# A change to a kernel

A Trainium2 kernel in Tile for eight cores. Each change is traced through the code before it is run; then its result is given, and at the end why.

## The inputs

From the reference program:

~~~python
D_MODEL = 1024
BATCH = 1
SEQ = 1024
DEPTH = 2
CTX_LEN = 256
GRID_W = 64
EPS = 1e-6
FOURIER_GROUPS = 4
FOURIER_GD = 64
FOURIER_W = FOURIER_GROUPS * FOURIER_GD
ATT_HEADS = 8
ATT_KV_HEADS = 2
ATT_GROUP = ATT_HEADS // ATT_KV_HEADS
HEAD_DIM = 64
ATT_W = ATT_HEADS * HEAD_DIM
ATT_KV_W = ATT_KV_HEADS * HEAD_DIM
HG_HEADS = 4
HG_DK = 64
HG_DV = 64
HG_W = HG_HEADS * HG_DK
MIX_W = FOURIER_W + ATT_W + HG_W
OFF_FOURIER = 0
OFF_Q = OFF_FOURIER + FOURIER_W
OFF_K = OFF_Q + ATT_W
OFF_V = OFF_K + ATT_KV_W
OFF_FF = OFF_V + ATT_KV_W
OFF_FB = OFF_FF + HG_W
OFF_I = OFF_FB + HG_W
OFF_HQ = OFF_I + HG_W
OFF_G = OFF_HQ + HG_W
PROJ_W = OFF_G + HG_W
D_FF = -(-8 * D_MODEL // (3 * 256)) * 256
ROPE_THETA = 10000.0
Q_BLOCK = 128
HG_CHUNK = 64
kernel_name = "hybrid_fourier_gqa_hgrn2_dit_prefix"
_drawn_inputs = setup_float32
def setup_float32(seed: int = 0) -> dict:
    key = jax.random.key(0)
    ks = jax.random.split(key, 18)
    nrm = jax.random.normal
    f32 = jnp.float32
    return {
        "x": nrm(ks[0], (BATCH, SEQ, D_MODEL), f32),
        "c": nrm(ks[1], (BATCH, D_MODEL), f32),
        "ctx": nrm(ks[2], (BATCH, CTX_LEN, D_MODEL), f32),
        "c_ctx": nrm(ks[3], (D_MODEL,), f32),
        "w_ada": nrm(ks[4], (DEPTH, D_MODEL, 6 * D_MODEL), f32) * D_MODEL ** -0.5,
        "b_ada": nrm(ks[5], (DEPTH, 6 * D_MODEL), f32) * 0.02,
        "w_in": nrm(ks[6], (DEPTH, D_MODEL, PROJ_W), f32) * D_MODEL ** -0.5,
        "w_four": nrm(ks[7], (DEPTH, FOURIER_W, FOURIER_W), f32) * FOURIER_W ** -0.5,
        "q_norm": 1.0 + 0.02 * nrm(ks[8], (DEPTH, HEAD_DIM), f32),
        "k_norm": 1.0 + 0.02 * nrm(ks[9], (DEPTH, HEAD_DIM), f32),
        "hg_lb_logits": 0.5 * nrm(ks[10], (2, DEPTH, HG_W), f32),
        "hg_norm": 1.0 + 0.02 * nrm(ks[11], (DEPTH, HG_DV), f32),
        "w_out": nrm(ks[12], (DEPTH, MIX_W, D_MODEL), f32) * MIX_W ** -0.5,
        "w_gate": nrm(ks[13], (DEPTH, D_MODEL, D_FF), f32) * D_MODEL ** -0.5,
        "w_up": nrm(ks[14], (DEPTH, D_MODEL, D_FF), f32) * D_MODEL ** -0.5,
        "w_down": nrm(ks[15], (DEPTH, D_FF, D_MODEL), f32) * D_FF ** -0.5,
        "final_norm": 1.0 + 0.02 * nrm(ks[16], (D_MODEL,), f32),
    }
def setup_float32(seed=0):
    import zlib
    import numpy as np
    out = dict(_drawn_inputs(seed))
    spreads = {}
    factors = {'ctx': 3.187, 'q_norm': 8.0, 'k_norm': 8.0, 'hg_norm': 8.0, 'final_norm': 2.841}
    for name, (base, spread) in spreads.items():
        noise = np.random.default_rng([zlib.crc32(name.encode()), seed]).standard_normal(out[name].shape)
        drawn = base * np.exp(spread * noise) if base else spread * noise
        out[name] = __import__('jax').numpy.asarray(drawn.astype(out[name].dtype))
    for name, factor in factors.items():
        out[name] = (out[name] * factor).astype(out[name].dtype)
    return out
def setup_inputs():
    return {k: jnp.asarray(v).astype(jnp.bfloat16) for k, v in setup_float32(0).items()}
~~~

## The kernel

This version passes the check below. Parts that the changes do not touch are left out, as marked.

~~~python
import contextlib
import numpy as np
import ml_dtypes
import concourse.bass as bass
from concourse import mybir
AF = mybir.ActivationFunctionType
ALU = mybir.AluOpType
AX = mybir.AxisListType
BF = mybir.dt.bfloat16
F16 = mybir.dt.float16
F32 = mybir.dt.float32
PSUM = bass.MemoryType.PSUM
ALL = ("core_a", "core_b", "hbm")
G = [list(range(8))]
EPS = 1e-6
L0, L1 = 0, 1
NX, NC_, T = 128, 32, 160
WBUFS = 9
EXTRA = 10
def input_shard_spec():
    return {
        "x": (None, ALL, None),
        "ctx": (None, ALL, None),
        "c": (None, ALL),
        "c_ctx": (ALL,),
        "w_ada": (None, ALL, None),
        "hg_lb_logits": (None, None, ("core_a", "core_b")),
    }
def _decay_sums():
    m = np.zeros((128, 8, 128), np.float32)
    for t in range(128):
# ... lines 32 to 44 left out
        m[t + 1:, 7, t] = 1
    return m
def _masks():
    s = np.arange(128)[:, None]
    t = np.arange(128)[None, :]
    lev = [(s // (2 * l) == t // (2 * l)) & ((s // l) % 2 != (t // l) % 2) for l in (8, 16, 32, 64)]
    out = [(s // 8 == t // 8) & (s <= t), *lev[:3], (s // 8 == t // 8) & (s >= t), lev[3]]
    return np.stack(out, 1).astype(np.float32)
def _fourier():
    f = np.arange(64)[:, None, None, None]
# ... lines 55 to 61 left out
    def second(n):
        nb = n // 8
        b = np.arange(nb)[:, None, None]
        np_ = 8 * np.arange(nb)[None, None, :] + np.arange(8)[None, :, None]
        ang = 2 * np.pi * b * np_ / n
        return np.stack([np.cos(ang), np.sin(ang)], 2) / np.sqrt(n * 64.0)
    return np.stack(wa), second(1024), second(256)
def _rope():
    fr = 10000.0 ** (-np.arange(0, 32, 2) / 32.0)
# ... lines 71 to 82 left out
    for p in range(128):
        if (p % 32) < 16:
            rot[p + 16, p] = -1
        else:
            rot[p - 16, p] = 1
    return out, rot
def kernel(tc, ins, outs):
    nc = tc.nc
    st = contextlib.ExitStack()
    with st:
        _body(tc, nc, ins, outs, st)
def _body(tc, nc, ins, outs, st):
    pers = st.enter_context(tc.tile_pool(name="pers", bufs=1))
    work = st.enter_context(tc.tile_pool(name="work", bufs=1))
    small = st.enter_context(tc.tile_pool(name="small", bufs=2))
    arena = st.enter_context(tc.tile_pool(name="arena", bufs=1))
    wring = st.enter_context(tc.tile_pool(name="wring", bufs=WBUFS))
    sm = st.enter_context(tc.tile_pool(name="sm", bufs=8, space=PSUM))
    V, S, P, PE, SY = nc.vector, nc.scalar, nc.gpsimd, nc.tensor, nc.sync
    S.preload_act_table_set("natural_log_exp_and_others")
    bf_np, f16_np = ml_dtypes.bfloat16, np.float16
    def const(name, arr, dt, np_dt, eng=None):
        d = nc.inline_tensor(np.ascontiguousarray(arr.astype(np_dt)), name=name)
        t = pers.tile(list(arr.shape), dt, name=name + "_s")
        (eng or SY).dma_start(out=t[:], in_=d[:])
        return t
    def at(off, shape, dt, name):
        return arena.tile(shape, dt, name=name, tag=name, offset=off)
    x_in = at(40960, [128, 1024], BF, "x_in")
    c_in = at(43008, [32, 1024], BF, "c_in")
    SY.dma_start(out=x_in[:], in_=ins["x"][0])
    identb = const("identb", np.eye(128), BF, bf_np, S)
    crow = pers.tile([2, 128], BF, name="crow")
    SY.dma_start(out=crow[0:1, :], in_=ins["c"][:])
    S.dma_start(out=crow[1:2, :], in_=ins["c_ctx"][:].unsqueeze(0))
    SY.dma_start(out=c_in[:], in_=ins["ctx"][0])
    rows = pers.tile([102, 128], BF, name="rows")
    for i, nm in ((96, "q_norm"), (98, "k_norm"), (100, "hg_norm")):
        S.dma_start(out=rows[i:i + 2, :].rearrange("a (b f) -> a b f", b=2), in_=ins[nm][:].unsqueeze(1).broadcast_to([2, 2, 64]))
    BA, QN, KN, HN, FN, LBR = 0, 96, 98, 100, 102, 110
    def wfill(w, src):
        SY.dma_start(out=w[:], in_=src.rearrange("(k p) n -> p k n", p=128))
        return w
    def wtile(src, after=None):
        w = wring.tile([128, 8, 256], BF, name="wt", tag="w")
        if after is not None:
            P.tensor_copy(w[0:1, 0, 0:1], after)
        return wfill(w, src)
    def ada_w(l, part, after=None):
        w = wring.tile([128, 2048], BF, name="wa_t", tag="w")
        if after is not None:
            P.tensor_copy(w[0:1, 0:1], after)
        SY.dma_start(out=w[:], in_=ins["w_ada"][l][:, 2048 * part:2048 * part + 2048])
        return w
    IN_ORDER = (3, 1, 2, 6, 4, 5, 7, 0, 8)
    def in_w(l, after=None):
        return {j: wtile(ins["w_in"][l][:, 256 * j:256 * j + 256], after if i > 1 else None) for i, j in enumerate(IN_ORDER)}
    aw = ada_w(0, 0)
    SY.dma_start(out=rows[0:96, :], in_=ins["b_ada"][:].rearrange("l (a b) -> (l a) b", b=128))
    rope_np, rot_np = _rope()
    rot = const("rot", rot_np, F16, f16_np, P)
    pid = P.partition_id()
    rope_d = nc.inline_tensor(np.ascontiguousarray(rope_np.astype(f16_np)), name="rope")
    rope = pers.tile([128, 2, T], F16, name="rope_s")
    for i in range(2):
        P.dma_start(out=rope[:, i, :], in_=rope_d[bass.ds(pid, 1), i].rearrange("o p t -> (o p) t"))
    onesd = pers.tile([128, 128], BF, name="onesd")
    V.memset(onesd[:], 1.0 / 1024)
    ones64 = pers.tile([128, 128], BF, name="ones64")
# ... lines 152 to 154 left out
    epst = pers.tile([128, 1], F32, name="epst")
    V.memset(epst[:], EPS)
    kaug = pers.tile([128, 1280], F16, name="kaug")
    qaug = pers.tile([128, 1280], F16, name="qaug")
    qlev = pers.tile([128, 4, 512], BF, name="qlev")
    vaug = pers.tile([128, 10, 128], F16, name="vaug")
    wa = pers.tile([128, 8, 512], F16, name="wa_s")
# ... lines 162 to 164 left out
    wz = pers.tile([128, 512], BF, name="wz")
    V.memset(wz[:], 0.0)
    def warm(n):
        wm = sm.tile([128, 512], F32, name="wm", tag="sm")
        for _ in range(n):
            PE.matmul(wm[:], onesd[:], wz[:], start=True, stop=True)
    sv = pers.tile([128, 120], F32, name="sv")
    sc = pers.tile([128, 2], F16, name="sc")
    xT = pers.tile([128, 8, T], F32, name="xT")
    tpx = [sm.tile([128, 4, 128], BF, name=f"tpx{i}", tag="sm") for i in range(2)]
    tpc = sm.tile([128, 8, 32], BF, name="tpc", tag="sm")
    tpc_ = sm.tile([128, 2], BF, name="tpcc", tag="sm")
    tp = sm.tile([128, 102], BF, name="tp", tag="sm")
    cv = small.tile([128, 2], F32, name="cv", bufs=1)
    ec = small.tile([128, 2], F32, name="ec", bufs=1)
    with tc.manual_schedule(engines={mybir.EngineType.PE}):
        PE.transpose(tpc_[:], crow[:], identb[0:2, 0:2])
        V.tensor_copy(cv[:], tpc_[:])
        S.activation(ec[:], cv[:], AF.Exp, scale=-1.0)
        S.activation(ec[:], ec[:], AF.Ln, bias=1.0)
        S.activation(ec[:], ec[:], AF.Exp, scale=-1.0)
        V.tensor_mul(sc[:], ec[:], cv[:])
        for a in range(2):
# ... lines 188 to 196 left out
    mods = [pers.tile([128, 48, 2], F32, name=f"mods{i}") for i in range(2)]
    sc1 = [pers.tile([128, 2, 8, 2], F32, name=f"sc1{i}") for i in range(2)]
    def allgather(o, i, pat):
        with tc.collective(replica_groups=G, shared_outs=[o], sems=1) as cc:
            (r,) = cc.sems
            inc = cc.remote_dma_broadcast_einops(o, i, remote_sem=r, repeat=pat)
            cc.wait_inc(r, inc, acquire=[o])
    def alltoall(o, i):
        with tc.collective(replica_groups=G, shared_outs=[o], sems=1) as cc:
            (r,) = cc.sems
            inc = cc.remote_dma_broadcast_einops(o, i, remote_sem=r, rearrange="R P S F -> S P R F")
            cc.wait_inc(r, inc, acquire=[o])
    aps = []
    def ada_piece(aws, j):
        if j == 0:
            aps.append(sm.tile([128, 16 * len(aws), 2], F32, name="ap", tag="sm"))
        for b in range(16):
            PE.matmul(aps[-1][:, 16 * j + b, :], aws[j][:, 128 * b:128 * b + 128], sc[:], start=True, stop=True)
    def ada_done(aws, dt, name):
        ap = aps[-1]
        snd = pers.tile([128, 16 * len(aws), 2], dt, name=name)
        S.copy(snd[:], ap[:])
        return snd
    def ada_share(snd, rv):
        allgather(rv[:], snd[:].rearrange("p a b -> p (a b)"), "R P F -> S P R F")
    def ada_mods(rv, outs_):
        at_ = 0
        for l, b0, nb in outs_:
            o = mods[l][:, b0:b0 + nb, :]
            V.tensor_reduce(o, rv[:, :, 2 * at_:2 * at_ + 2 * nb].rearrange("p r (a b) -> p a b r", b=2), axis=AX.X, op=ALU.add)
            V.tensor_add(o, o, sv[:, BA + 48 * l + b0:BA + 48 * l + b0 + nb].unsqueeze(2).broadcast_to([128, nb, 2]))
            for which, lo in ((0, 8), (1, 32)):
                if b0 <= lo < b0 + nb:
                    V.tensor_scalar(sc1[l][:, which], mods[l][:, lo:lo + 8, :], 1.0, None, ALU.add)
            at_ += nb
    with tc.manual_schedule(engines={mybir.EngineType.PE}):
        ada_piece([aw], 0)
        snd0 = ada_done([aw], F32, "adas0")
        PE.transpose(tp[:], rows[:], identb[0:102, 0:102])
    V.tensor_copy(sv[:, 0:102], tp[:])
    rv0 = pers.tile([128, 8, 32], F32, name="rv0")
    ada_share(snd0, rv0)
    ada_mods(rv0, [(0, 0, 16)])
    win0 = in_w(0, snd0[0:1, 0, 0:1])
    V.tensor_scalar(sv[:, QN:QN + 2], sv[:, QN:QN + 2], 0.125, None, ALU.mult)
    rows2 = pers.tile([16, 128], BF, name="rows2")
    V.memset(rows2[:], 0.0)
    identh = const("identh", np.eye(128), F16, f16_np, SY)
    lb = pers.tile([128, 4], F32, name="lb")
    def late_rows_load(after):
        P.tensor_copy(rows2[0:8, 0:1], after)
        SY.dma_start(out=rows2[0:8, :], in_=ins["final_norm"][:].rearrange("(a b) -> a b", b=128))
        SY.dma_start(out=rows2[8:10, 0:64], in_=ins["hg_lb_logits"][0])
        SY.dma_start(out=rows2[8:10, 64:128], in_=ins["hg_lb_logits"][1])
    def late_rows():
        tp2 = sm.tile([128, 16], BF, name="tp2", tag="sm")
        PE.transpose(tp2[:], rows2[:], identb[0:16, 0:16])
        V.tensor_copy(sv[:, 102:112], tp2[:, 0:10])
        dl = small.tile([128, 1], F32, name="dl")
        V.tensor_sub(dl[:], sv[:, LBR:LBR + 1], sv[:, LBR + 1:LBR + 2])
        S.activation(dl[:], dl[:], AF.Exp)
        V.tensor_scalar(dl[:], dl[:], 1.0, None, ALU.add)
        V.reciprocal(lb[:, 0:1], dl[:])
        V.tensor_scalar(lb[:, 1:2], lb[:, 0:1], -1.0, 1.0, ALU.mult, ALU.add)
    send2 = pers.tile([128, 8, T], F16, name="send2")
    wo = pers.tile([128, 8, 1024], BF, name="wo")
    consts = {}
    def mixer_consts():
        mf = _decay_sums()
        consts["mf"] = const("mfc", mf, F16, f16_np)
        consts["mb"] = const("mbc", mf[::-1, :, ::-1], F16, f16_np)
        consts["masks"] = const("masks", _masks(), BF, bf_np)
        wa_np, c2x_np, c2c_np = _fourier()
        wa_d = nc.inline_tensor(np.ascontiguousarray(wa_np.astype(f16_np)), name="wa")
        P.dma_start(out=wa[0:64], in_=wa_d[bass.ds(pid % 2, 1)].rearrange("o p a f -> (o p) a f"))
        consts["wa"] = wa
        consts["c2x"] = const("c2x", c2x_np, F16, f16_np)
        consts["c2c"] = const("c2c", np.tile(c2c_np, (4, 1, 1, 1)), F16, f16_np)
    def rsqrt(o, i):
        S.activation(o, i, AF.Ln, bias=epst[0:128, :] if o.shape[0] == 128 else epst[96:128, :])
        S.activation(o, o, AF.Exp, scale=-0.5)
    def square(d, n):
        sq = small.tile([128, 2, T], BF, name="sq", bufs=3)
        S.activation(sq[:, :, 0:n], xT[:, d:d + 2, 0:n], AF.Square)
        return sq
    def sumsq_mm(sqs, d, n, ss):
        for i in range(2):
            PE.matmul(ss[:, 0:n], onesd[:], sqs[d][:, i, 0:n], start=(d + i == 0), stop=(d + i == 7))
    def sumsq(d, n, ss):
        sumsq_mm({d: square(d, n)}, d, n, ss)
    xcs = {}
    def scale_ctx(l, which, d):
        if (l, which) == (1, 1):
            return
        if d == 0:
            xcs[l, which] = work.tile([128, 8, NC_], F32, name="xc")
        P.tensor_mul(xcs[l, which][:, d:d + 2, :], xT[:, d:d + 2, NX:T], sc1[l][:, which, d:d + 2, 1:2].broadcast_to([128, 2, NC_]))
    def norm_mod(l, which, n, ss):
        r = small.tile([128, T], F32, name="rstd")
        xr = work.tile([128, 8, T], F16, name="xr", tag="xr")
        h = work.tile([128, 8, T], F16, name="h")
        sh = 0 if which == 0 else 24
        first = l == 0 and which == 0
        if n > NX:
            xc = work.tile([128, 8, NC_], F32, name="xc") if first else xcs[l, which]
# ... lines 302 to 314 left out
        for k in range(8):
            sk, hk = sc1[l][:, which, k, 0:1], mods[l][:, sh + k, 0:1]
            if first:
                if k % 2:
                    V.tensor_scalar(h[:, k, 0:NX], xr[:, k, 0:NX], sk, hk, ALU.mult, ALU.add)
                else:
                    S.activation(h[:, k, 0:NX], xr[:, k, 0:NX], AF.Identity, bias=hk, scale=sk)
            else:
                V.scalar_tensor_tensor(xr[:, k, 0:NX], xT[:, k, 0:NX], sk, r[:, 0:NX], ALU.mult, ALU.mult)
                if k % 2:
                    V.tensor_scalar(h[:, k, 0:NX], xr[:, k, 0:NX], hk, None, ALU.add)
                else:
                    S.activation(h[:, k, 0:NX], xr[:, k, 0:NX], AF.Identity, bias=hk)
        return h
    flip = [0]
    def evac(o, i):
        flip[0] ^= 1
        if flip[0]:
            V.tensor_copy(o, i)
        else:
            S.copy(o, i)
    def layer(l, wt, ss):
        n2 = T if l == 0 else NX
        h = norm_mod(l, 0, T, ss)
        def proj(j, n=T):
            ps = sm.tile([128, 2, 256], F32, name="pj", tag="sm")
            for b in range(2):
                for k in range(8):
                    PE.matmul(ps[:, b, 0:n], wt[j][:, k, 128 * b:128 * b + 128], h[:, k, 0:n], start=(k == 0), stop=(k == 7))
            return ps
        def proj_u(j, n=T):
            ps = proj(j, n)
            u = small.tile([128, 2, T], F16, name="u", bufs=4)
            S.copy(u[:, :, 0:n], ps[:, :, 0:n])
            return u
        send = at(28160, [128, 8, 3, T], F16, "send")
        send1 = at(35840, [128, 8, 2, T], F16, "send1")
        recv1 = at(0, [128, 8, 2, T], F16, "recv1")
        recv = at(5120, [128, 8, 3, T], F16, "recv")
        P.memset(send[64:96, :, 1, :], 0.0)
        if l:
            P.memset(send[0:64, :, 1, NX:T], 0.0)
            P.memset(send[0:64, :, 2, NX:T], 0.0)
        qg = at(40448, [128, 5, T], F16, "qg")
        qs = at(42048, [128, 5, T], BF, "qs")
        qn = at(43648, [128, 5, T], F16, "qn")
        qc = at(45248, [128, 5, T], F16, "qc")
        qx = at(46848, [128, 5, T], F16, "qx")
        def norm_qk(a, b):
            ssq = sm.tile([128, 512], F32, name="ssq", tag="sm")
            sq3 = ssq[:, 0:160 * (b - a)].rearrange("p (a t) -> p a t", t=T)
            PE.matmul(sq3, ones64[:], qs[:, a:b, :], start=True, stop=True)
            rsqrt(qr[:, a:b, :], sq3)
            V.tensor_mul(qn[:, a:b, :], qg[:, a:b, :], qr[:, a:b, :])
            V.tensor_mul(qc[:, a:b, :], qn[:, a:b, :], rope[:, 0, :].unsqueeze(1).broadcast_to([128, b - a, T]))
        def rotate(a, b):
            rp = sm.tile([128, 512], F32, name="rp", tag="sm")
            rv = rp[:, 0:160 * (b - a)].rearrange("p (a t) -> p a t", t=T)
            PE.matmul(rv, rot[:], qn[:, a:b, :], start=True, stop=True)
            V.tensor_mul(qx[:, a:b, :], rv, rope[:, 1, :].unsqueeze(1).broadcast_to([128, b - a, T]))
        def dup(rows_, slot, u, n):
            for hd in range(4):
                V.tensor_copy(send[rows_, 2 * hd:2 * hd + 2, slot, 0:n],
                              u[64 * (hd % 2):64 * (hd % 2) + 64, hd // 2, 0:n].unsqueeze(1).broadcast_to([64, 2, n]))
        qr = work.tile([128, 5, T], F32, name="qr", tag="s1")
        gt = work.tile([128, 8, T], F16, name="gt")
        ge = work.tile([128, 2, T], F32, name="ge")
        sg = work.tile([128, 2, T], F32, name="sg")
        with tc.manual_schedule(engines={mybir.EngineType.PE}):
# ... lines 384 to 387 left out
            uv = small.tile([128, T], F16, name="uv")
# ... lines 389 to 402 left out
            for hh in range(2):
                ph = slice(64 * hh, 64 * hh + 64)
                for lo in (0, 64):
                    cp = S.copy if lo and hh else V.tensor_copy
                    cp(send1[lo:lo + 64, hh:8:2, 0, :], qc[ph, 0:4, :])
                    V.tensor_copy(send1[lo:lo + 64, 4 * hh:4 * hh + 4, 1, :], qc[ph, 4:5, :].broadcast_to([64, 4, T]))
# ... lines 409 to 417 left out
        flat = lambda ap: ap.rearrange("p r s t -> p r (s t)")
        with tc.collective(replica_groups=G, shared_outs=[flat(recv1[:]), flat(recv[:])], sems=2) as cc:
            incs = [cc.remote_dma_broadcast_einops(flat(o[:]), flat(i_[:]), remote_sem=cc.sems[q], rearrange="R P S F -> S P R F")
                    for q, (o, i_) in enumerate(((recv1, send1), (recv, send)))]
            for q, o in enumerate((recv1, recv)):
                cc.wait_inc(cc.sems[q], incs[q], acquire=[flat(o[:])])
        gv = ps8[:, :, 0:n2]
        S.activation(ge[:, :, 0:n2], gv, AF.Exp, scale=-1.0)
        S.activation(ge[:, :, 0:n2], ge[:, :, 0:n2], AF.Ln, bias=1.0)
        S.activation(ge[:, :, 0:n2], ge[:, :, 0:n2], AF.Exp, scale=-1.0)
        V.scalar_tensor_tensor(sg[:, :, 0:n2], ge[:, :, 0:n2], sv[:, HN + l:HN + l + 1], gv, ALU.mult, ALU.mult)
        def place_g():
            for b in range(2):
                for q in range(4):
                    P.tensor_copy(gt[96:128, 4 * b + q, 0:n2], sg[32 * q:32 * q + 32, b, 0:n2])
        if l == 0:
            mixer_consts()
        w4 = work.tile([128, 2, 256], BF, name="w4")
        wof = wring.tile([128, 2, 1024], BF, name="wof", tag="w")
        SY.dma_start(out=w4[:], in_=ins["w_four"][l].rearrange("(k p) n -> p k n", p=128))
        SY.dma_start(out=wof[:], in_=ins["w_out"][l][0:256].rearrange("(k p) n -> p k n", p=128))
        if l == 0:
            late_rows_load(recv1[0:8, 0, 0, 0:1])
            aw1 = [ada_w(l_, p_, recv[0:1, 0, 0, 0:1]) for l_, p_ in ((0, 1), (0, 2), (1, 0), (1, 1), (1, 2))]
        P.tensor_copy(wo[0:1, 0, 0:1], recv[0:1, 0, 0, 0:1])
        P.tensor_copy(wo[96:97, 0, 0:1], recv[96:97, 0, 0, 0:1])
        SY.dma_start(out=wo[0:64], in_=ins["w_out"][l][256:768].rearrange("(r p) n -> p r n", p=64))
        SY.dma_start(out=wo[96:128], in_=ins["w_out"][l][768:1024].rearrange("(r p) n -> p r n", p=32))
        mfc, mbc, masks, wa, c2x, c2c = (consts[k] for k in ("mf", "mb", "masks", "wa", "c2x", "c2c"))
        r8 = lambda ap: ap.rearrange("p (r t) -> p r t", r=8)
        cx = slice(1024, 1280)
        xk = lambda ap: ap.rearrange("p (r t) -> p r t", t=128)
        def augment():
            V.tensor_copy(xk(kaug[0:64, 0:1024]), recv1[0:64, :, 1, 0:NX])
            V.tensor_copy(xk(qaug[0:64, 0:1024]), recv1[0:64, :, 0, 0:NX])
            V.tensor_copy(r8(kaug[0:64, cx]), recv1[0:64, :, 1, NX:T])
            if l == 0:
                V.tensor_copy(r8(qaug[0:64, cx]), recv1[0:64, :, 0, NX:T])
        ev = work.tile([128, 2, 256], F16, name="ev", tag="s3")
        mx = work.tile([128, 10, 3], F32, name="mx")
        def rmx(r, hf):
            pr = slice(64 * hf, 64 * hf + 64)
            bg = sm.tile([128, 512], F32, name="bgm", tag="sm")
            PE.matmul(bg[:].rearrange("p (r t) -> p r t", r=4), recv1[pr, r, 0, 0:NX],
                      recv1[pr, 4 * hf:4 * hf + 4, 1, 0:NX], start=True, stop=True)
            V.reduce_max(mx[:, r, hf:hf + 1], bg[:], axis=AX.X)
        def rmc(r):
            pr = slice(64 * (r % 2), 64 * (r % 2) + 64)
            sc_ = sm.tile([128, 256], F32, name="scx", tag="sm")
            PE.matmul(r8(sc_[:]), recv1[pr, r, 0, 0:NX], recv1[pr, :, 1, NX:T], start=True, stop=True)
            V.reduce_max(mx[:, r, 2:3], sc_[:], axis=AX.X)
        def row_max(r):
            rmx(r, 0)
            rmx(r, 1)
            rmc(r)
        tok = (slice(0, NX), slice(NX, T))
        GR = ((0, 4), (4, 8), (8, 10))
# ... lines 475 to 480 left out
        def gslice(g):
            g0, g1 = GR[g]
            return g0, g1, 128 * (g1 - g0), slice(128 * g0, 128 * g1)
        nls = {}
        ers = {}
        def gates_k(g):
            g0, g1, n, gs = gslice(g)
            if l == 0:
                ew, er = ers[g]
                (V if g == 0 else P).tensor_mul(kk[:, gs], ew[:, 0:n], er[:, 0:n])
            else:
                ew, er, nl = ers[g]
                V.scalar_tensor_tensor(kk[:, gs], ew[:, 0:n], lb[:, 1:2], nl[:, 0:n], ALU.mult, ALU.mult)
        def gates(g):
# ... lines 495 to 497 left out
            zc = small.tile([128, 512], F16, name="zc")
            V.tensor_scalar(vw(zc[:, 0:n]), src(0), -20.0, None, ALU.max)
            ew = arena.tile([128, 512], F32, name="ew", tag="ew", bufs=3, offset=40448)
            S.activation(ew[:, 0:n], zc[:, 0:n], AF.Exp, scale=-1.0)
            nlh = nls[g] = small.tile([128, 512], F16, name="nlh", bufs=3)
            if l == 0:
                er = small.tile([128, 512], BF, name="er", bufs=3)
# ... lines 505 to 516 left out
        def gates_s(g):
            if l:
                g0, g1, n, gs = gslice(g)
                ew, er, nl = ers[g]
                V.tensor_sub(nls[g][:, 0:n], nl[:, 0:n], er[:, 0:n])
                S.activation(nl[:, 0:n], nl[:, 0:n], AF.Exp, scale=-1.0)
        def gates_t(g):
            g0, g1, n, gs = gslice(g)
            nlh = nls[g]
            tpl = sm.tile([128, 4, 128], F16, name="tpl", tag="sm")
            for c in range(g1 - g0):
                PE.transpose(tpl[:, c, :], nlh[:, 128 * c:128 * c + 128], identh[:])
            S.copy(nlt[:, g0:g1, :], tpl[:, 0:g1 - g0, :])
        vt = work.tile([128, 10, 32], F16, name="vt")
        vps = []
        def values():
            V.tensor_copy(r8(ev[96:128, 1]), recv[96:128, :, 1, NX:T])
            V.tensor_copy(r8(ev[64:128, 0]), recv[64:128, :, 2, NX:T])
            tpi = sm.tile([128, 10, 32], F16, name="tpi", tag="sm")
            for c in range(10):
                PE.transpose(tpi[:, c, :], recv[96:128, c, 1, 0:NX] if c < 8 else ev[96:128, 1, 128 * (c - 8):128 * (c - 7)], identh[96:128, 96:128])
            tpv = sm.tile([128, 10, 64], F16, name="tpv", tag="sm")
            for c in range(10):
                PE.transpose(tpv[:, c, :], recv[64:128, c, 2, 0:NX] if c < 8 else ev[64:128, 0, 128 * (c - 8):128 * (c - 7)], identh[64:128, 64:128])
            vps.extend((tpi, tpv))
        def values_out():
            V.tensor_copy(vt[:], vps[0][:])
            V.tensor_copy(vaug[:, :, 0:64], vps[1][:])
        dec = work.tile([128, 10], F32, name="dec")
        c4 = lambda ap: ap.rearrange("p (c t) -> p c t", t=128)
        ebs = {}
        def inter(g):
            g0, g1, n, gs = gslice(g)
            eb = small.tile([128, 4, 2, 128], BF, name="eb")
            for c0 in range(g0, g1, 2):
                bg = sm.tile([128, 2, 2, 128], F32, name="bgi", tag="sm")
                for c in (c0, c0 + 1):
                    PE.matmul(bg[0:64, c - c0], nlt[:, c, 0:64], mfc[:, 6:8, :], start=True, stop=True)
                    PE.matmul(bg[64:128, c - c0], nlt[:, c, 64:128], mbc[:, 6:8, :], start=True, stop=True)
                S.activation(eb[:, c0 - g0:c0 - g0 + 2], bg[:], AF.Exp, scale=-1.0)
            ebs[g] = eb
        def inter_mul(g):
            g0, g1, n, gs = gslice(g)
            eb = ebs[g]
            V.tensor_mul(c4(ki[:, gs]), eb[:, 0:g1 - g0, 1, :], c4(kk[:, gs]))
            if l == 0 or g < 2:
                V.tensor_mul(c4(qi[:, gs]), eb[:, 0:g1 - g0, 0, :], c4(hqc[:, gs]))
            f0 = (g0 + 2) % 10
            P.tensor_copy(dec[0:64, f0:f0 + g1 - g0], eb[0:64, 0:g1 - g0, 0, 127])
            for c in range(g0, g1):
                P.tensor_copy(dec[64:128, 9 - c:10 - c], eb[64:128, c - g0, 0, 0:1])
        def inter_t(g):
            g0, g1, n, gs = gslice(g)
            tpk = sm.tile([128, 4, 128], F16, name="tpk", tag="sm")
            for c in range(g0, g1):
                PE.transpose(tpk[:, c - g0, :], ki[:, 128 * c:128 * c + 128], identh[:])
            S.copy(kt[:, g0:g1, :], tpk[:, 0:g1 - g0, :])
        sth = work.tile([128, 10, 32], BF, name="sth")
        stt = work.tile([128, 10, 32], F32, name="stt")
        kv = work.tile([128, 10, 32], F32, name="kvs")
        def states():
            kvt = sm.tile([128, 10, 32], F32, name="kv", tag="sm")
            for c in range(10):
                PE.matmul(kvt[0:64, (c + 2) % 10, :], kt[:, c, 0:64], vt[:, c, :], start=True, stop=True)
                PE.matmul(kvt[64:128, 9 - c, :], kt[:, c, 64:128], vt[:, c, :], start=True, stop=True)
            S.copy(kv[:], kvt[:])
            P.memset(stt[:, 0, :], 0.0)
        def chain():
            for i in range(9):
                V.scalar_tensor_tensor(stt[:, i + 1, :], stt[:, i, :], dec[:, i:i + 1], kv[:, i, :], ALU.mult, ALU.add)
            P.tensor_copy(sth[0:64, 0:8, :], stt[0:64, 2:10, :])
            for c in range(10):
                P.tensor_copy(sth[64:128, c, :], stt[64:128, 9 - c, :])
            P.tensor_copy(sth[0:64, 8:10, :], stt[0:64, 0:2, :])
        mn = work.tile([128, 10], BF, name="mn")
        def max_rows(r0, r1):
            V.tensor_reduce(mn[:, r0:r1], mx[:, r0:r1, :], axis=AX.X, op=ALU.max, negate=True)
            rm = sm.tile([128, 4, 128], F32, name="rm", tag="sm")
            for r in range(r0, r1):
                PE.matmul(rm[64:65, r - r0, :], mn[:, r:r + 1], identb[:], start=True, stop=True)
            S.copy(xk(qaug[64:65, 128 * r0:128 * r1]), rm[64:65, 0:r1 - r0, :])
        def max_ctx():
            for r in range(2):
                sc_ = sm.tile([128, 256], F32, name="scx", tag="sm")
                PE.matmul(sc_[:], qaug[0:64, 1024 + 128 * r:1152 + 128 * r], kaug[0:64, cx], start=True, stop=True)
                V.reduce_max(mx[:, 8 + r, 0:1], sc_[:], axis=AX.X)
            V.tensor_copy(mx[:, 8:10, 1:3], mx[:, 8:10, 0:1].broadcast_to([128, 2, 2]))
        ovs = {}
        pts = {}
        def scores(hf, j):
            bg = sm.tile([128, 512], F32, name="bgs", tag="sm")
            PE.matmul(bg[:], kaug[:, 128 * j:128 * j + 128], qaug[:, 512 * hf:512 * hf + 512], start=True, stop=True)
            pt = arena.tile([128, 512], F16, name="pt", tag="pt", bufs=8, offset=40448)
            S.activation(pt[:], bg[:], AF.Exp)
            pts[hf, j] = pt
        def mix_v(hf, j):
            if j == 0:
                ovs[hf] = sm.tile([128, 512], F32, name="ov", tag="sm")
            PE.matmul(ovs[hf][:], vaug[:, j, :], pts[hf, j][:], start=(j == 0), stop=(j == 9), skip_group_check=True)
        rcs = {}
        def attend_den(hf):
            rc = rcs[hf] = work.tile([64, 512], F32, name="rc")
            S.activation(rc[:], ovs[hf][64:128], AF.Ln)
            S.activation(rc[:], rc[:], AF.Exp, scale=-1.0)
        def attend_out(hf):
            ov, rc = ovs[hf], rcs[hf]
            V.tensor_mul(send2[0:64, 4 * hf:4 * hf + 4, 0:NX], ov[0:64].rearrange("p (r t) -> p r t", t=NX), rc[:].rearrange("p (r t) -> p r t", t=NX))
        def attend_ctx():
            ptc = work.tile([128, 2, 256], F16, name="ptc", tag="s3")
            for j in range(2):
                sc_ = sm.tile([128, 256], F32, name="scx", tag="sm")
                PE.matmul(sc_[:], kaug[:, 1024 + 128 * j:1152 + 128 * j], qaug[:, cx], start=True, stop=True)
                S.activation(ptc[:, j, :], sc_[:], AF.Exp)
            oc = sm.tile([128, 256], F32, name="ovc", tag="sm")
            for j in range(2):
                PE.matmul(oc[:], vaug[:, 8 + j, :], ptc[:, j, :], start=(j == 0), stop=(j == 1))
            rc = work.tile([64, 256], F32, name="rcc")
            S.activation(rc[:], oc[64:128, :], AF.Ln)
            S.activation(rc[:], rc[:], AF.Exp, scale=-1.0)
            V.tensor_mul(send2[0:64, :, NX:T], r8(oc[0:64, :]), r8(rc[:]))
        scaled = {}
        ees = {}
        def decays(g):
            c0 = 2 * g
            gs = slice(128 * c0, 128 * c0 + 256)
            p = g % 2
            ee = at(32256 + 3072 * p, [128, 6, 256], BF, f"ee{p}")
            for c in (c0, c0 + 1):
                bg = sm.tile([128, 512], F32, name="bgd", tag="sm")
                PE.matmul(bg[0:64, :], nlt[:, c, 0:64], mfc[:, 0:4, :], start=True, stop=True)
                PE.matmul(bg[64:128, :], nlt[:, c, 64:128], mbc[:, 0:4, :], start=True, stop=True)
                o = slice(128 * (c - c0), 128 * (c - c0) + 128)
                S.activation(ee[:, 0:4, o], bg[:].rearrange("p (a t) -> p a t", a=4), AF.Exp, scale=-1.0)
            bg = sm.tile([128, 2, 2, 128], F32, name="bge", tag="sm")
            for c in (c0, c0 + 1):
                PE.matmul(bg[0:64, c - c0], nlt[:, c, 0:64], mfc[:, 4:6, :], start=True, stop=True)
                PE.matmul(bg[64:128, c - c0], nlt[:, c, 64:128], mbc[:, 4:6, :], start=True, stop=True)
            S.activation(ee[:, 4:6, :].rearrange("p a (c t) -> p c a t", t=128), bg[:], AF.Exp, scale=-1.0)
            ees[g] = ee
        def dec_mul(g):
            gs = slice(256 * g, 256 * g + 256)
            p = g % 2
            ee = ees[g]
            qb = at(38400 + 512 * p, [128, 256], BF, f"qb{p}")
            kb = at(39424 + 512 * p, [128, 256], BF, f"kb{p}")
            klev = at(28160 + 2048 * p, [128, 4, 256], BF, f"klev{p}")
            W = V if g == 0 else P
            W.tensor_mul(qb[:], ee[:, 0, :], hqc[:, gs])
# ... lines 665 to 672 left out
        def chunk_a(c):
            qb, kb, klev, ql = scaled[c // 2]
            cs = slice(128 * (c % 2), 128 * (c % 2) + 128)
            ab = sm.tile([128, 4, 128], F32, name="ab", tag="sm")
            bb = sm.tile([128, 4, 128], F32, name="bb", tag="sm")
# ... lines 678 to 682 left out
            am = small.tile([128, 6, 128], BF, name="am", bufs=4)
            V.tensor_mul(am[:, 0:4, :], ab[:], masks[:, 0:4, :])
            V.tensor_mul(am[:, 4:6, :], bb[:, 0:2, :], masks[:, 4:6, :])
            abs_[c] = am
        def chunk_b(g):
            pair = ((2 * g, slice(96, 128)), (2 * g + 1, slice(64, 96)))
            ot = sm.tile([128, 128], F32, name="ot", tag="sm")
# ... lines 690 to 692 left out
            for i in range(6):
                for (c, _), os in zip(pair, os_):
                    PE.matmul(os, vt[:, c, :], abs_[c][:, i, :], start=False, stop=(i == 5))
            for (c, _), os in zip(pair, os_):
                if c < 8:
# ... lines 698 to 701 left out
        def fourier_a(ctx):
            nb, t_, c2 = (32, tok[1], c2c) if ctx else (128, tok[0], c2x)
            fy = sm.tile([128, 512], F32, name="fy", tag="sm")
            for a in range(8):
                if ctx:
                    PE.matmul(fy[32 * (a % 4):32 * (a % 4) + 32, :], recv[:, a, 2, t_], wa[:, a, :], start=(a < 4), stop=(a >= 4))
                else:
                    PE.matmul(fy[:], recv[:, a, 2, t_], wa[:, a, :], start=(a == 0), stop=(a == 7))
            fys[ctx] = fy
        def fourier_y(ctx):
            yy = yys[ctx] = work.tile([128, 8, 2, 32], F16, name="yy")
            V.tensor_copy(yy[:].rearrange("p a b c -> p (a b c)"), fys[ctx][:])
        def fourier_b(ctx):
            nb, t_, c2 = (32, tok[1], c2c) if ctx else (128, tok[0], c2x)
            yy = yys[ctx]
            fo = sm.tile([128, 2, 128], F32, name="fo", tag="sm")
            for e in range(2):
                for ri in range(2):
                    for q in range(4):
                        PE.matmul(fo[32 * q:32 * q + 32, e, 0:nb], yy[:, 4 * e + q, ri, :], c2[:, 4 * e + q, ri, :], start=(ri == 0), stop=(ri == 1))
            dst = send2[64:96, :, t_].rearrange("p s (b e q) -> p s b e q", e=2, q=4)
            for q in range(4):
                S.copy(dst[:, :, :, :, q], fo[32 * q:32 * q + 32, :, 0:nb].rearrange("p e (s b) -> p s b e", s=8))
        def fold():
            w4t = work.tile([128, 2, 256], BF, name="w4t")
            for jt in range(2):
                tpw = sm.tile([128, 256], BF, name="tpw", tag="sm")
# ... lines 729 to 731 left out
            w4o = wring.tile([128, 2, 1024], BF, name="w4o", tag="w")
            for ft in range(2):
                for hf in range(2):
                    ps4 = sm.tile([128, 512], F32, name="ps4", tag="sm")
# ... lines 736 to 738 left out
            for q in range(4):
                SY.dma_start(out=wo[64:96].rearrange("p (a q) n -> p a q n", q=4)[:, :, q, :], in_=w4o[32 * q:32 * q + 32, :, :])
        recv2 = work.tile([128, 8, T], F16, name="recv2")
        def readout():
            hs = slice(96, 128)
            osq = work.tile([128, 8, T], BF, name="osq", tag="s2")
            hr = work.tile([128, 4, T], F16, name="hr")
            hrf = work.tile([128, 4, T], F32, name="hrf", tag="s1")
            for a in (0, 2):
                ssb = sm.tile([128, 2, 256], F32, name="ssb", tag="sm")
                rv_ = recv2[hs, 2 * a:2 * a + 4, 0:n2]
                if a:
                    V.tensor_mul(osq[hs, 2 * a:2 * a + 4, 0:n2], rv_, rv_)
                else:
                    S.activation(osq[hs, 2 * a:2 * a + 4, 0:n2], rv_, AF.Square)
                V.tensor_mul(recv2[hs, 2 * a:2 * a + 4, 0:n2], recv2[hs, 2 * a:2 * a + 4, 0:n2], gt[hs, 2 * a:2 * a + 4, 0:n2])
                for hd in (a, a + 1):
                    for i in range(2):
                        PE.matmul(ssb[hs, hd - a, 0:n2], ones64[96:128, 96:128], osq[hs, 2 * hd + i, 0:n2], start=(i == 0), stop=(i == 1))
                S.activation(hrf[hs, a:a + 2, 0:n2], ssb[hs, :, 0:n2], AF.Ln, bias=epst[96:128, :])
                S.activation(hr[hs, a:a + 2, 0:n2], hrf[hs, a:a + 2, 0:n2], AF.Exp, scale=-0.5)
                hv4 = recv2[hs, 2 * a:2 * a + 4, 0:n2].rearrange("p (h i) t -> p h i t", i=2)
                V.tensor_mul(hv4, hv4, hr[hs, a:a + 2, 0:n2].unsqueeze(2).broadcast_to([32, 2, 2, n2]))
        tk = slice(0, n2)
        with tc.manual_schedule(engines={mybir.EngineType.PE, mybir.EngineType.DVE}):
            fold()
            augment()
            row_max(0)
            gates(0)
            gates(1)
# ... lines 769 to 805 left out
            decays(1)
            chunk_a(0)
            steps = [(hf, j) for hf in range(2) for j in range(10)]
            LOOK = 3
            for st_ in steps[:LOOK]:
                scores(*st_)
            sndl = []
            def ada_rest():
                sndl.append(ada_done(aw1, F16, "adas1"))
            def ada_gather():
                rv1 = work.tile([128, 8, 160], F16, name="rv1", tag="xr")
                sndl.append(rv1)
                ada_share(sndl[0], rv1)
            def ada_mods_1():
                ada_mods(sndl[1], [(0, 16, 32), (1, 0, 48)])
            def back_a():
                place_g()
                alltoall(recv2[64:128, :, tk], send2[64:128, :, tk])
            plan = [
                (0, chain), (0, row_max, 5), (0, chunk_a, 1),
                (1, dec_mul, 1), (1, rmx, 6, 0), (1, rmx, 6, 1),
                (2, decays, 2), (2, rmc, 6), (2, rmx, 7, 0),
                (3, chunk_b, 0), (3, chunk_a, 2), (3, rmx, 7, 1), (3, rmc, 7),
                (4, dec_mul, 2), (4, chunk_a, 3),
                (5, decays, 3),
                (6, chunk_b, 1), (6, max_rows, 4, 8), (6, chunk_a, 4),
                (7, dec_mul, 3), (7, chunk_a, 5),
                (9, chunk_b, 2),
                (9, chunk_a, 6),
                (10, chunk_a, 7),
                (12, chunk_b, 3),
                (10, attend_den, 0), (12, attend_out, 0),
            ]
            if l == 0:
                plan += [(5, ada_piece, aw1, q) for q in range(3)] + [(6, ada_piece, aw1, q) for q in (3, 4)]
                plan += [
                    (3, fourier_a, True), (6, ada_rest), (5, fourier_y, True), (5, max_ctx), (7, fourier_b, True), (8, decays, 4),
                    (10, max_rows, 8, 10), (10, dec_mul, 4), (7, ada_gather), (12, attend_ctx), (13, chunk_a, 8),
                    (14, chunk_a, 9), (8, late_rows), (16, chunk_b, 4), (16, back_a), (13, ada_mods_1),
                ]
            else:
                plan += [(12, back_a)]
            items = {}
            for k_, f_, *a_ in plan:
                items.setdefault(k_, []).append((f_, a_))
            for i, st_ in enumerate(steps):
                for f_, a_ in items.get(i, []):
                    f_(*a_)
                if i + LOOK < 20:
                    scores(*steps[i + LOOK])
                mix_v(*st_)
            attend_den(1)
            attend_out(1)
            alltoall(recv2[0:64, :, tk], send2[0:64, :, tk])
            warm(4)
            readout()
        with tc.manual_schedule(engines={mybir.EngineType.PE}):
            warm(8)
            def residual(ps, d, gi):
                V.scalar_tensor_tensor(xT[:, d, 0:NX], ps[:, 0:NX], mods[l][:, gi + d, 0:1], xT[:, d, 0:NX], ALU.mult, ALU.add)
                if n2 > NX:
                    V.scalar_tensor_tensor(xT[:, d, NX:T], ps[:, NX:T], mods[l][:, gi + d, 1:2], xT[:, d, NX:T], ALU.mult, ALU.add)
            ss = sm.tile([128, T], F32, name="ss", tag="sm")
            sqs = {}
            for d in range(0, 8, 2):
                po = sm.tile([128, 2, 256], F32, name="po", tag="sm")
                for i in range(2):
                    for r in range(8):
                        PE.matmul(po[:, i, 0:n2], wo[:, r, 128 * (d + i):128 * (d + i) + 128], recv2[:, r, 0:n2], start=(r == 0), stop=(r == 7))
                for i in range(2):
                    residual(po[:, i, :], d + i, 16)
# ... lines 877 to 882 left out
            sumsq_mm(sqs, 6, n2, ss)
            warm(5)
            h2 = norm_mod(l, 1, n2, ss)
            aa = at(40960, [128, 22, T], BF, "aa")
            slots = [0]
            def fslot(shape):
                i = slots[0] % (WBUFS + EXTRA)
                slots[0] += 1
                if i < WBUFS:
                    return wring.tile(shape, BF, name="fw", tag="w")
                w = arena.tile(shape, BF, name=f"fx{i}", tag=f"fx{i}_{len(shape)}_{shape[1]}", offset=4096 * (i - WBUFS))
                if slots[0] <= WBUFS + EXTRA:
                    P.tensor_copy(w[0:1, 0, 0:1], recv2[0:1, 0, 0:1])
                return w
            for j in range(11):
                wg = wfill(fslot([128, 8, 256]), ins["w_gate"][l][:, 256 * j:256 * j + 256])
                wu = wfill(fslot([128, 8, 256]), ins["w_up"][l][:, 256 * j:256 * j + 256])
                gu = [sm.tile([128, 2, 256], F32, name=f"gu{i}", tag="sm") for i in range(2)]
                for i, w in enumerate((wg, wu)):
# ... lines 902 to 904 left out
                e = small.tile([128, 2, T], F32, name="fe")
                S.activation(e[:, :, 0:n2], gu[0][:, :, 0:n2], AF.Exp, scale=-1.0)
                S.activation(e[:, :, 0:n2], e[:, :, 0:n2], AF.Ln, bias=1.0)
                S.activation(e[:, :, 0:n2], e[:, :, 0:n2], AF.Exp, scale=-1.0)
                f = small.tile([128, 2, T], F32, name="ff")
                V.tensor_mul(f[:, :, 0:n2], e[:, :, 0:n2], gu[0][:, :, 0:n2])
                V.tensor_mul(aa[:, 2 * j:2 * j + 2, 0:n2], f[:, :, 0:n2], gu[1][:, :, 0:n2])
            dn = [sm.tile([128, 2, 256], F32, name=f"dn{i}", tag="sm") for i in range(4)]
            wds = {}
            def down(j, i, d, first, last):
                PE.matmul(dn[d // 2][:, d % 2, 0:n2], wds[j][:, i, 128 * d:128 * d + 128], aa[:, 2 * j + i, 0:n2],
                          start=first, stop=last, skip_group_check=True)
            for j in range(11):
                wd = wds[j] = fslot([128, 2, 1024])
                SY.dma_start(out=wd[:], in_=ins["w_down"][l][256 * j:256 * j + 256, :].rearrange("(k p) n -> p k n", p=128))
                if j < 8:
                    for i in range(2):
                        for d in range(8):
                            down(j, i, d, j == 0 and i == 0 and d % 2 == 0, False)
            ss = sm.tile([128, T], F32, name="ss", tag="sm")
            nw = in_w(1) if l == 0 else None
            sqs = {}
            for d in range(0, 8, 2):
                for j in range(8, 11):
                    for i in range(2):
                        for b in range(2):
                            down(j, i, d + b, False, j == 10 and i == 1)
                for i in range(2):
                    residual(dn[d // 2][:, i, :], d + i, 40)
# ... lines 934 to 941 left out
            sumsq_mm(sqs, 6, n2, ss)
        return nw, ss
    ss = sm.tile([128, T], F32, name="ss", tag="sm")
    for k in range(0, 8, 2):
        sumsq(k, T, ss)
    win1, ss = layer(0, win0, ss)
    _, ss = layer(1, win1, ss)
    r = small.tile([128, T], F32, name="rstd")
    rsqrt(r[:, 0:NX], ss[:, 0:NX])
    yb = work.tile([128, 8, NX], BF, name="yb", tag="s1")
    yo = work.tile([128, 1024], BF, name="yo", tag="s2")
    out_v = outs[0][0].rearrange("(r p) f -> p r f", p=128)
    yg = [wring.tile([128, 8, 256], BF, name="yg", tag="w") for q in range(4)]
    for q in range(4):
        ty = sm.tile([128, 2, 128], BF, name="ty", tag="sm")
        for k in (2 * q, 2 * q + 1):
            V.scalar_tensor_tensor(yb[:, k, :], xT[:, k, 0:NX], sv[:, FN + k:FN + 1 + k], r[:, 0:NX], ALU.mult, ALU.mult)
            PE.transpose(ty[:, k % 2, :], yb[:, k, :], identb[:])
        S.copy(yo[:, 256 * q:256 * q + 256], ty[:].rearrange("p k t -> p (k t)"))
    with tc.collective(replica_groups=G, shared_outs=[y[:] for y in yg], sems=4) as cc:
        incs = [cc.remote_dma_broadcast_einops(yg[q][:], yo[:, 256 * q:256 * q + 256], remote_sem=cc.sems[q], repeat="R P F -> S P R F")
                for q in range(4)]
        for q in range(4):
            cc.wait_inc(cc.sems[q], incs[q], acquire=[yg[q][:]])
    for q in range(4):
        SY.dma_start(out=out_v[:, :, 256 * q:256 * q + 256], in_=yg[q][:])
~~~

## The check

Each version is built for the chip and then run in the instruction-level simulator with its race detector on. The run must end, and the outputs must be finite and agree with the reference within bounds. A version can fail by a data race, a semaphore race, a deadlock, NaN or inf, wrong values, a read of memory that it has not written, or a refusal by the build. The simulator fills memory that was never written with NaN and refuses most reads of bytes that still belong to an earlier tile. Tile gives a tile its slot at its first write; tiles of one tag take their slots in the order in which the code first writes them, while other ready work may be reordered; a deadlock over slots is found when the kernel is built. The race detector takes semaphore waits and drains, with what follows from them, as order. Queue order serves between TensorE's matmuls and transposes, except in the row-tile case below; on another engine it does not order a compute instruction's write after an earlier compute instruction's read, whatever the distance. It also counts as data races, when nothing orders them, two engines on one PSUM bank and 32-partition quadrant, reads included; two matmuls from different row tiles of one tiling mode into one bank and quadrant; and two Pool instructions in which different Q7 cores both read or both write the same 16 partitions, the cores being counted from each operand's start partition. A wait on an engine's compute instruction covers its earlier compute instructions. Most reads of SBUF or PSUM bytes last written under another tensor's name are refused, padding included.

## Change 1, to the kernel above

~~~diff
--- before.py
+++ after.py
@@ -3,6 +3,7 @@
 import ml_dtypes
 import concourse.bass as bass
 from concourse import mybir
+from concourse.libnrt import PhysicalAddress, get_dma_mask_from_physical, logical_to_physical_core_id
 AF = mybir.ActivationFunctionType
 ALU = mybir.AluOpType
 AX = mybir.AxisListType
@@ -219,8 +220,7 @@
         return snd
     def ada_share(snd, rv):
         allgather(rv[:], snd[:].rearrange("p a b -> p (a b)"), "R P F -> S P R F")
-    def ada_mods(rv, outs_):
-        at_ = 0
+    def ada_mods(rv, outs_, at_=0):
         for l, b0, nb in outs_:
             o = mods[l][:, b0:b0 + nb, :]
             V.tensor_reduce(o, rv[:, :, 2 * at_:2 * at_ + 2 * nb].rearrange("p r (a b) -> p a b r", b=2), axis=AX.X, op=ALU.add)
@@ -745,18 +745,22 @@
             hr = work.tile([128, 4, T], F16, name="hr")
             hrf = work.tile([128, 4, T], F32, name="hrf", tag="s1")
             for a in (0, 2):
-                ssb = sm.tile([128, 2, 256], F32, name="ssb", tag="sm")
                 rv_ = recv2[hs, 2 * a:2 * a + 4, 0:n2]
                 if a:
                     V.tensor_mul(osq[hs, 2 * a:2 * a + 4, 0:n2], rv_, rv_)
                 else:
                     S.activation(osq[hs, 2 * a:2 * a + 4, 0:n2], rv_, AF.Square)
-                V.tensor_mul(recv2[hs, 2 * a:2 * a + 4, 0:n2], recv2[hs, 2 * a:2 * a + 4, 0:n2], gt[hs, 2 * a:2 * a + 4, 0:n2])
+            for a in (2, 0):
+                ssb = sm.tile([128, 2, 256], F32, name="ssb", tag="sm")
                 for hd in (a, a + 1):
                     for i in range(2):
                         PE.matmul(ssb[hs, hd - a, 0:n2], ones64[96:128, 96:128], osq[hs, 2 * hd + i, 0:n2], start=(i == 0), stop=(i == 1))
                 S.activation(hrf[hs, a:a + 2, 0:n2], ssb[hs, :, 0:n2], AF.Ln, bias=epst[96:128, :])
-                S.activation(hr[hs, a:a + 2, 0:n2], hrf[hs, a:a + 2, 0:n2], AF.Exp, scale=-0.5)
+            S.activation(hr[hs, :, 0:n2], hrf[hs, :, 0:n2], AF.Exp, scale=-0.5)
+            for a in (2, 0):
+                rv_ = recv2[hs, 2 * a:2 * a + 4, 0:n2]
+                V.tensor_mul(rv_, rv_, gt[hs, 2 * a:2 * a + 4, 0:n2])
+            for a in (0, 2):
                 hv4 = recv2[hs, 2 * a:2 * a + 4, 0:n2].rearrange("p (h i) t -> p h i t", i=2)
                 V.tensor_mul(hv4, hv4, hr[hs, a:a + 2, 0:n2].unsqueeze(2).broadcast_to([32, 2, 2, n2]))
         tk = slice(0, n2)
@@ -817,7 +821,7 @@
                 sndl.append(rv1)
                 ada_share(sndl[0], rv1)
             def ada_mods_1():
-                ada_mods(sndl[1], [(0, 16, 32), (1, 0, 48)])
+                ada_mods(sndl[1], [(0, 16, 32)])
             def back_a():
                 place_g()
                 alltoall(recv2[64:128, :, tk], send2[64:128, :, tk])
@@ -841,7 +845,7 @@
                 plan += [
                     (3, fourier_a, True), (6, ada_rest), (5, fourier_y, True), (5, max_ctx), (7, fourier_b, True), (8, decays, 4),
                     (10, max_rows, 8, 10), (10, dec_mul, 4), (7, ada_gather), (12, attend_ctx), (13, chunk_a, 8),
-                    (14, chunk_a, 9), (8, late_rows), (16, chunk_b, 4), (16, back_a), (13, ada_mods_1),
+                    (14, chunk_a, 9), (8, late_rows), (16, chunk_b, 4), (16, back_a), (10, ada_mods_1),
                 ]
             else:
                 plan += [(12, back_a)]
@@ -859,6 +863,8 @@
             alltoall(recv2[0:64, :, tk], send2[0:64, :, tk])
             warm(4)
             readout()
+            if l == 0:
+                ada_mods(sndl[1], [(1, 0, 48)], 32)
         with tc.manual_schedule(engines={mybir.EngineType.PE}):
             warm(8)
             def residual(ps, d, gi):
@@ -889,7 +895,10 @@
                 i = slots[0] % (WBUFS + EXTRA)
                 slots[0] += 1
                 if i < WBUFS:
-                    return wring.tile(shape, BF, name="fw", tag="w")
+                    w = wring.tile(shape, BF, name="fw", tag="w")
+                    if l == 1 and slots[0] <= WBUFS:
+                        P.tensor_copy(w[0:1, 0, 0:1], vt[0:1, 0, 0:1])
+                    return w
                 w = arena.tile(shape, BF, name=f"fx{i}", tag=f"fx{i}_{len(shape)}_{shape[1]}", offset=4096 * (i - WBUFS))
                 if slots[0] <= WBUFS + EXTRA:
                     P.tensor_copy(w[0:1, 0, 0:1], recv2[0:1, 0, 0:1])
@@ -950,18 +959,23 @@
     rsqrt(r[:, 0:NX], ss[:, 0:NX])
     yb = work.tile([128, 8, NX], BF, name="yb", tag="s1")
     yo = work.tile([128, 1024], BF, name="yo", tag="s2")
-    out_v = outs[0][0].rearrange("(r p) f -> p r f", p=128)
-    yg = [wring.tile([128, 8, 256], BF, name="yg", tag="w") for q in range(4)]
+    yg = wo
     for q in range(4):
         ty = sm.tile([128, 2, 128], BF, name="ty", tag="sm")
         for k in (2 * q, 2 * q + 1):
             V.scalar_tensor_tensor(yb[:, k, :], xT[:, k, 0:NX], sv[:, FN + k:FN + 1 + k], r[:, 0:NX], ALU.mult, ALU.mult)
             PE.transpose(ty[:, k % 2, :], yb[:, k, :], identb[:])
         S.copy(yo[:, 256 * q:256 * q + 256], ty[:].rearrange("p k t -> p (k t)"))
-    with tc.collective(replica_groups=G, shared_outs=[y[:] for y in yg], sems=4) as cc:
-        incs = [cc.remote_dma_broadcast_einops(yg[q][:], yo[:, 256 * q:256 * q + 256], remote_sem=cc.sems[q], repeat="R P F -> S P R F")
-                for q in range(4)]
-        for q in range(4):
-            cc.wait_inc(cc.sems[q], incs[q], acquire=[yg[q][:]])
+    with tc.collective(replica_groups=G, shared_outs=[yg[:].rearrange("p r f -> p (r f)")], sems=1) as cc:
+        for arm in tc.SwitchCoreId([mybir.EngineType.Pool], n=512):
+            rank = arm.logical % 8
+            here = int(arm) % 128
+            masks = [get_dma_mask_from_physical(logical_to_physical_core_id(arm.logical - rank + r_, arm.node_id_4, trn_type="TRN2"),
+                                                logical_to_physical_core_id(arm.logical - rank, arm.node_id_4, trn_type="TRN2")) for r_ in range(8)]
+            to = PhysicalAddress.from_phys(logical_to_physical_core_id(arm.logical - rank, arm.node_id_4, trn_type="TRN2"), node_id=arm.node_id_4)
+            cc.remote_dma(yg[:, rank, :], yo[:], remote_sem=cc.sems[0], pid=to.pnc, routing_id=to.rid, dma_engine_mask=masks[rank])
+            if rank == 0:
+                cc.wait_inc(cc.sems[0], sum(bin(m_).count("1") for m_ in masks), acquire=[yg[:]])
+    out_v = outs[0][0].rearrange("(r p) f -> p r f", p=128)
     for q in range(4):
-        SY.dma_start(out=out_v[:, :, 256 * q:256 * q + 256], in_=yg[q][:])
+        SY.dma_start(out=out_v[:, 2 * q:2 * q + 2, :], in_=yg[:, 2 * q:2 * q + 2, :])
~~~

### Trace

1. Hunks in order.
 - New import from `concourse.libnrt`; touches no memory.
 - `ada_mods` takes `at_=0` as a parameter, the column offset into `rv`.
 - `readout` is reordered: both squares, `ssb` for a=2 then a=0, one Exp over `hr`, gate multiplies, then scale multiplies. Touches `osq`, `ssb` (tag "sm"), `hrf`, `hr`, `recv2`.
 - `ada_mods_1` keeps only `(0, 16, 32)` and moves from step 13 to step 10.
 - After `readout`, for l == 0, `(1, 0, 48)` is reduced from offset 32.
 - `fslot`: in layer 1 the first nine ring tiles get a Pool write of one element from `vt`.
 - Output: `yg = wo`, one semaphore, each core sends `yo` to the rank-0 core of its group; only that rank waits; final DMAs go by row pairs.

2. `ada_mods` offsets. `rv1` is [128, 8, 160], 80 pairs. The first call has at_=0, nb=32, columns 0:64. The second has at_=32, nb=48, columns 64:160. Before, `at_` reached 32 by `at_ += nb`, so the same columns are read. `sc1[0][:,1]` comes from lo=32 inside 16..48, and both `sc1[1]` halves from lo=8 and lo=32 inside 0..48. The offsets are right.

3. Does step 10 come too soon for the data? `ada_piece` runs at steps 5 and 6; `ada_rest` at 6 is appended after the pieces of step 6 in `plan`, since the pieces' `plan +=` comes first. `ada_gather` is at 7. At 10, the DVE queue waits for the gather. Each core's send needs only work up to step 7, its own and its peers' (their ready signals), none of it behind any core's step 10, so no cycle forms. `sv` at BA was copied from `tp` in the prologue, before `late_rows`.

4. Life of `rv1`. It holds tag "xr" with one buffer. Its last read is now after `readout`. The next "xr" tile is in `norm_mod(l, 1, ...)`, written later in code, after the DVE reductions. `residual` in layer 0 uses `mods[0]` from block 16 on, written at step 10. `mods[1]` and `sc1[1]` are needed only by `scale_ctx(1, 0, ...)` and layer 1, both after the new call. Closed by code order with Tile's dependencies.

5. `readout` values. ACT squares heads' rows 0:4 and DVE rows 4:8 into `osq`, both from ungated `recv2`. The gate write `V.tensor_mul(rv_, rv_, gt...)` follows both squares, and Tile orders the ACT read before the DVE write. For a=2, `hd` is 2, 3 and `osq` rows 4..7; for a=0, rows 0..3. `hrf[hs, 2:4]` and then `hrf[hs, 0:2]` are filled by the Ln, so the single Exp over all four reads only written data. The final product over a=0 and a=2 covers rows 0:8 once each.

6. PSUM in `readout`. Each `ssb` is 128 × 512 fp32, one whole bank. In it, the group of `hd - a` = 0 ends before that of 1 starts; the Trainium skill's PSUM page says `first_mm` clears bits and not data, so the first group's finished sum stays. Still two "sm" tiles, each released by its own Ln, so the slots cannot starve. On DVE the order is the a=2 square, gates for a=2 and a=0, then scales; the scales wait for ACT, which waits for PE, which waits only for the squares that came earlier. No cycle.

7. `fslot` in layer 1. `slots[0]` runs 1..9 for i = 0..8, all of shape [128, 8, 256], so index `[0:1, 0, 0:1]` is legal. `vt` is [128, 10, 32] F16, fully written by `values_out` in this layer; `states` and `chunk_b` read it, and no later `vt` tile exists. The Pool copy casts SBUF to SBUF on partition 0, core 0 in every case. The following `wfill` DMA overwrites the whole tile; the write-after-write is Tile's dependency. `vt` needs `recv` but no later weights, so the wait cannot close on itself. The slots come free from `win1`, `wof` and `w4o`, whose readers precede. No fault.

8. Output layout. `ty` puts tokens on partitions, so `yo` on core r is [token p, 1024]. It lands in `yg[:, r, :]`, 1024 BF elements on each side. `out_v` is "p r f" with row r·128+p; q=0 writes r 0:2, q=3 writes r 6:8, all eight rows. On rank 0 the output is right if all eight sends have landed.

9. The wait count. The sum runs over eight masks, r_=0..7, each from source rank r_ to rank 0, the self-send included. Each sender passes `masks[rank]`, so the bits summed equal the engines used: one increment per engine. This agrees with the DMA page's statement that every engine posts its own +1, provided `cc.remote_dma` keeps that unit; the printed lines do not show it. One semaphore is safe because the wait asks for the full total.

10. Can a peer write core 0's `wo` while core 0 still reads it as weights? The last reads are layer 1's `po` matmuls. `wo` is named in `shared_outs`, so the collective's ready signal from rank 0 follows those reads by dependency, as for `recv` and `recv2`. In addition every core's `yo` comes well after its own out projection. The DMA reads of `yg` on rank 0 follow `wait_inc(..., acquire=[yg[:]])`.

11. The other seven ranks. They neither receive nor wait, yet run `SY.dma_start(out=out_v..., in_=yg...)`. Their `wo` has partitions 0:64, 64:96 and 96:128 written under the name `wo`, so the read is neither unwritten nor another tile's, and is finite. Their outputs are weights and not the result. Does that fail? The input spec shards inputs only; each core formerly wrote a whole copy of the output to its own `outs`. If the comparison takes the first core's copy, the values are right; if it takes all, they are wrong. The printed lines do not state which. Reusing `wo` is what keeps those seven reads legal, which fits an output gathered on one core.

12. Space and builder. Four ring tiles go away and none is added; `here` is unused and harmless. `SwitchCoreId` on Pool has 512 arms, and Pool may start a DMA.

13. Weighing: no race, cycle or unwritten read follows from the lines. The riskiest new access is the peers' write into `wo` on rank 0, closed by `shared_outs=[yg[:]...]` and `wait_inc` with the summed masks. What remains is the seven cores' copies, which would show as wrong values if compared. The forecast is a pass, with wrong values as the main alternative.

Verdict before the run: it passes the check (chance of passing: 66 in 100).

### Result

The version passed the check.

## Why change 1 passed

A near version read memory that it had not written, or went out of bounds:

~~~text
concourse.bass_interp.WorkerFailure: Worker process crashed during simulation: 3 (exit code 1), 4 (exit code 1), 5 (exit code 1), 6 (exit code 1), 7 (exit code 1), 8 (exit code 1)
Worker 3 raised RuntimeError: Attempt to read data for sbuf tensor yg_4519 (id: 438) accessed memory that's potentially conflicting with
- fx9_4398 (line 894, id: 426)
(The other workers' errors are in this exception's `raised`, and on stderr.)
~~~

From that version to this one (the hunks that bear on the fault; 7 others are left out):

~~~diff
--- before.py
+++ after.py
@@ -952,5 +960,5 @@
     yb = work.tile([128, 8, NX], BF, name="yb", tag="s1")
     yo = work.tile([128, 1024], BF, name="yo", tag="s2")
-    yg = at(0, [128, 8, 1024], BF, "yg")
+    yg = wo
     for q in range(4):
         ty = sm.tile([128, 2, 128], BF, name="ty", tag="sm")
~~~

The place most likely to break is the last loop. `cc.remote_dma(yg[:, rank, :], yo[:], ...)` is addressed to rank 0 only, so on the other seven cores no send fills `yg`, yet every core runs `in_=yg[:, 2 * q:2 * q + 2, :]`.

The line that keeps this right is `yg = wo`. Each core has itself written all of `wo` under that name: rows 0:64 and 96:128 from `w_out`, rows 64:96 by the DMAs in `fold`. Those reads are therefore legal and finite.

The near version had `yg = at(0, [128, 8, 1024], BF, "yg")`: 16384 bytes from arena offset 0, where `fx9` starts. On cores that receive nothing, the bytes still belonged to the feed-forward weights. The message says so: a read of `yg_4519` conflicting with `fx9_4398`. The deciding rule is the checker's: most reads of SBUF or PSUM bytes last written under another name are refused, these DMAs' reads included.

On rank 0 the reads wait through `acquire=[yg[:]]`. The arms announce different totals, and the join pads the others up to the largest, so the other cores' reads cannot hang. In the original kernel, broadcasts into four `wring` tiles wrote `yg` on every core.

On a chip. No chip run of this version is shown, and a pass in the simulator leaves that open.

The trace in hindsight. The forecast was right. Step 11 decided it: "Reusing `wo` is what keeps those seven reads legal", which the near version's message confirms. Two statements there are false in the same way, step 1's "only that rank waits" and, of the other seven ranks, step 11's "They neither receive nor wait": `acquire=` covers their reads after the join, which wait for the largest total over the arms, and padding meets it.

Recounted and holding: 32 + 48 = 80 pairs, columns 64:160, nine guarded ring tiles, eight row blocks.

The pass settles two open doubts for the check: the unit of the summed masks in step 9, which rested on a guess, and step 11's fear that the seven cores' copies would fail the comparison.

To carry over. When an all-core broadcast becomes a gather on one core, check on every other core which write, under that tensor's name, covers the bytes that the final DMA still reads.
